# A change to a kernel

A Trainium2 kernel in raw Bass. Each change is traced through the code before it is run; then its result is given, and at the end why.

## The inputs

From the reference program:

~~~python
D_MODEL = 1024
BATCH = 1
SEQ = 256
DEPTH = 2
CONV_DIM = 512
CONV_WIDTH = 3
RET_HEADS = 4
RET_HEAD_DIM = 128
RET_DIM = RET_HEADS * RET_HEAD_DIM
GLA_HEADS = 4
GLA_KEY_HEAD_DIM = 64
GLA_VAL_HEAD_DIM = 128
GLA_KEY_DIM = GLA_HEADS * GLA_KEY_HEAD_DIM
GLA_VAL_DIM = GLA_HEADS * GLA_VAL_HEAD_DIM
GLA_GATE_RANK = 16
GLA_GATE_TAU = 16.0
N_BRANCHES = 3
CHUNK = 64
D_FF = (((8 * D_MODEL + 2) // 3 + 255) // 256) * 256
ROPE_BASE = 10000.0
EPS = 1e-6
IN_COLS = 3 * CONV_DIM + 4 * RET_DIM + 2 * GLA_KEY_DIM + 2 * GLA_VAL_DIM + GLA_GATE_RANK + N_BRANCHES * D_MODEL
GRID_W = 64
CTX_LEN = 256
CONV_K = 31
MLSTM_HEADS = 4
MLSTM_DIM = 1024
MLSTM_HEAD_DIM = MLSTM_DIM // MLSTM_HEADS
MLSTM_CHUNK = 64
M_INIT = -1e30
ATTN_HEADS = 8
ATTN_KV_HEADS = 2
ATTN_GROUP = ATTN_HEADS // ATTN_KV_HEADS
ATTN_HEAD_DIM = 64
ATTN_DIM = ATTN_HEADS * ATTN_HEAD_DIM
KV_DIM = ATTN_KV_HEADS * ATTN_HEAD_DIM
Q_BLOCK = 128
ROPE_THETA = 10000.0
D_FF_2 = 2816
FFN_CONV_K = 3
N_BRANCH = 3
def setup_inputs(seed=0):
    out = dict(first_inputs(seed))
    for name, value in second_inputs(seed + 1).items():
        if name != "x":
            out[name + "_2"] = value
    return out
def setup_inputs(seed=0):
    import zlib
    import numpy as np
    out = dict(_drawn_inputs(seed))
    spreads = {}
    factors = {'ada_b_2': 4.141,
     'norm1_w_2': 8.0,
     'norm2_w_2': 8.0,
     'branch_gate_b_2': 8.0,
     'conv_dw_b_2': 8.0,
     'conv_ln_w_2': 8.0,
     'conv_ln_b_2': 8.0,
     'mlstm_norm_w_2': 8.0,
     'q_norm_w_2': 8.0,
     'k_norm_w_2': 8.0,
     'ffn_conv_b_2': 8.0}
    for name, (base, spread) in spreads.items():
        noise = np.random.default_rng([zlib.crc32(name.encode()), seed]).standard_normal(out[name].shape)
        drawn = base * np.exp(spread * noise) if base else spread * noise
        out[name] = jnp.asarray(drawn.astype(out[name].dtype))
    for name, factor in factors.items():
        out[name] = (out[name] * factor).astype(out[name].dtype)
    return out
~~~

## The kernel

This version passes the check below. Parts that the changes do not touch are left out, as marked.

~~~python
import numpy as np
import concourse.bass as bass
from concourse import mybir
from concourse.alu_op_type import AluOpType as ALU
F32 = mybir.dt.float32
F32R = mybir.dt.float32r
I32 = mybir.dt.int32
ACT = mybir.ActivationFunctionType
AX_X = mybir.AxisListType.X
P = 128
D = 1024
KD = D // P
# ... lines 13 to 19 left out
RH, RD = 4, 128
GH, GK, GV = 4, 64, 128
# ... lines 22 to 64 left out
    at, n = [], l * ADA_LAYER
# ... lines 66 to 82 left out
        self.name, self.array, self.layer, self.rows, self.cols = name, array, layer, rows, cols
# ... lines 84 to 87 left out
def stream_tiles():
    full = list(range(KD))
    out = []
    def put(name, array, layer, cols, rows=None):
        out.append(Tile(name, array, layer, full if rows is None else rows, cols))
    cu, cb, cc, rq, rk, rv, rg, gq, gk, gv, gr, ga, gates = np.cumsum(
        [0, CONV, CONV, CONV, 512, 512, 512, 512, 256, 256, 512, 512, RANK]).tolist()
    for l in range(DEPTH):
# ... lines 96 to 99 left out
        for h in range(RH):
            put("rq", "w_in", l, span(rq + h * P))
            put("rk", "w_in", l, span(rk + h * P))
        for v in range(2):
            put("rv", "w_in", l, span(rv + 256 * v, 256))
# ... lines 105 to 127 left out
    for l in range(DEPTH):
        for step, i in mixer2(l):
# ... lines 130 to 140 left out
            elif step == "branch":
                name, rows = (("w_conv_out_2", 4), ("w_attn_out_2", 4), ("w_mlstm_out_2", KD))[i[0]]
                put("branch", name, l, span(i[1] * P), list(range(rows)))
            elif step in ("mq", "mk", "mo"):
                for j in range(2):
                    put(step, "w_in_2", l, span({"mq": mq, "mk": mk, "mo": mo}[step] + i * MD + j * P))
            elif step == "mv":
                put("mv", "w_in_2", l, span(mv + i * MD, MD))
        for f in range(KD):
            put("out", "w_out_2", l, span(f * P))
        for half in range(2):
            for t in range(half * FF_HALF, (half + 1) * FF_HALF):
                put("fa", "ffn_w_up_2", l, span(t * P))
                put("fg", "ffn_w_up_2", l, span(FF + t * P))
            for f in range(KD):
# ... lines 156 to 163 stand in the diff
        ("mean", 0), ("conv", 1), ("c", 2), ("take", 7), ("conv", 2), ("c", 3), ("gout", 0), ("conv", 3), ("rg", 0),
        ("norm", 0), ("gr", 0), ("split", 0), ("norm", 1)]
def att_pairs(l):
    return [(q, j, T2 if q >= 2 else SEQ) for q in range(0 if l < DEPTH - 1 else 2, 4) for j in range(AG)]
def att_before(l):
    return sum(len(att_pairs(i)) for i in range(l))
GATE_STEPS = [0, 1, 2, 3, 5, 6], [0, 1, 2, 3, 4, 5]
CONV_STEPS = [8, 9, 10, 11, 12, 13, 14, 16], [6, 6, 7, 7, 8, 8, 9, 9]
EARLY = 3
TAPS1 = [0, 6, 11, 16, 21, 26, CONV_K]
def mixer2(l):
    out = [("c", 0), ("c", 1), ("glu", 0), ("c", 2), ("c", 3), ("taps", (0, 0, CONV_K)), ("glu", 2),
           ("q", 0), ("q", 1), ("q", 2), ("q", 3), ("k", 0)]
    fill = [[("v", 0)], [("mg", 0)], [("vturn", 0), ("gturn", 0), ("gate", (0, KD - EARLY))], [("mq", 0), ("glsg", 0)],
            [("mk", 0)], [("mv", 0)], [("gate", (0, KD - 2)), ("gsum", 0), ("gate", (0, KD - 1))]]
# ... lines 179 to 249 left out
def vector_layout():
    at, out = 0, {}
# ... lines 252 to 255 left out
    for l in range(DEPTH):
# ... lines 257 to 259 left out
        put(("ret_gn_w", l), RH)
# ... lines 261 to 280 left out
VEC, N_VEC = vector_layout()
def pack_vectors(inputs):
    vec = np.zeros((P, N_VEC), np.float32)
    def columns(a):
        return np.ascontiguousarray(a.reshape(-1, P).T)
    for key, (at, n) in VEC.items():
        if key == "c":
            both = np.stack([inputs["c_ctx_2"], inputs["c_2"][0]])
            vec[:, at:at + n] = both.reshape(2, KD, P).transpose(2, 1, 0).reshape(P, n)
# ... lines 290 to 292 left out
        if name == "gla_w_a2":
            vec[:RANK, at:at + n] = a
        elif name == "mlstm_gate_b_2":
            vec[:, at:at + n] = np.broadcast_to(a, (P, n))
        elif name in ("q_norm_w_2", "k_norm_w_2"):
            vec[:, at] = np.concatenate([a, a])
        else:
            vec[:, at:at + n] = columns(a)
    return vec
# ... lines 302 to 307 left out
N_DECAY = RH * 3 * P
def constants():
# ... lines 310 to 336 left out
    decay = np.zeros((P, RH, 3, P), np.float32)
    for h in range(RH):
        log_g = np.log(1.0 - 2.0 ** (-5.0 - h))
        for b, off in enumerate((0, P, 0)):
            diff = n + off - p
            decay[:, h, b, :] = np.where(diff >= 0, np.exp(log_g * np.maximum(diff, 0)), 0.0)
# ... lines 343 to 349 left out
        self.engine, self.seen = engine, {}
    def need(self, sem, more=1):
        self.seen[sem.name] = self.seen.get(sem.name, 0) + more
        self.engine.wait_ge(sem, self.seen[sem.name])
# ... lines 354 to 358 left out
        self.engine, self.sem, self.n = engine, sem, 0
    def do(self, instruction):
        instruction.then_inc(self.sem, 1)
        self.n += 1
        return self.n
    def settle(self, n=None):
        self.engine.wait_ge(self.sem, self.n if n is None else n)
# ... lines 366 to 368 left out
class Place:
    def __init__(self):
        self.first_out, self.first_block, self.outs = [], [], []
        self.bank, self.before, last_out = [], [], {}
        out = block = 0
        for t in TILES:
            self.first_out.append(out)
# ... lines 376 to 395 left out
        for i, t in enumerate(TILES):
            b0, b1 = self.first_block[i], self.first_block[i] + t.k * t.wide
            for u in range(b0 // UNIT, (b1 - 1) // UNIT + 1):
                last = UNIT * (u + 1) - 1
                if b0 <= last < b1:
                    if t.wide == 2 or last == b1 - 1:
                        self.free[u] = ("tile", self.first_out[i] + self.outs[i])
# ... lines 403 to 405 left out
PLACE = Place()
FFN2_AT = [next(i for i, t in enumerate(TILES) if t.name == "fa" and t.layer == l) for l in range(DEPTH)]
def load_order():
# ... lines 409 to 412 left out
    def unit_after(i):
        return (PLACE.first_block[i] + TILES[i].k * TILES[i].wide - 1) // UNIT - 1
    order = [(n - RAW - SPLIT, 0, n) for n in range(N_UNITS)]
    for l in range(DEPTH):
# ... lines 417 to 424 left out
        used = [at(place) + (j if place in GATES + FFNS else 0)
                for place, units in enumerate(ADA_AT[l]) for j, _ in enumerate(units)]
# ... lines 427 to 431 left out
def mixer_stack_kernel(nc, stream, vectors, consts, decay, gla_masks, positions, x_in, ctx_in, out):
# ... lines 433 to 454 left out
    vec = sbuf.put("vec", [P, N_VEC])
# ... lines 456 to 475 left out
    dec = e.put("dec", [P, RH, 3 * P])
    gmask = e.put("gmask", [P, len(GLA_LEVELS) + 1, P], I32)
    cos1 = e.put("cos1", [P, SEQ])
    sin1 = e.put("sin1", [P, SEQ])
# ... lines 480 to 487 left out
    rq_raw = r.put("rq_raw", [P, RH, 2, SEQ])
    rqk = r.put("rqk", [P, RH, 2, SEQ])
# ... lines 490 to 506 left out
    silu_r, silu_g = spare_hi[:, 0:RH, 0:SEQ], spare_hi[:, RH:RH + GH, 0:SEQ]
# ... lines 508 to 515 left out
    rv = r.put("rv", [P, 2, RH * RD])
    gv = r.put("gv", [P, 2, GH * GV])
    o_ret = r.put("o_ret", [P, RH, SEQ])
    o_gla = r.put("o_gla", [P, GH, SEQ])
# ... lines 520 to 573 left out
    def v_(name, l, i=0, n=1):
        return vec[:, VEC[name, l][0] + i:VEC[name, l][0] + i + n]
# ... lines 576 to 587 left out
    STAT, X = banks[2], banks[3:8]
# ... lines 589 to 591 left out
    o_rows = [X[4][:, 0:P], STAT[:, 0:P]]
    def ctx_row(k):
        return X[k % 4][:, 0:SEQ]
    half_sum = STAT[:, 0:SEQ]
    def sem(name):
        return nc.alloc_semaphore(name)
    raw_loaded = [sem(f"raw_loaded{i}") for i in range(RAW)]
    ada_loaded = [sem(f"ada_loaded{i}") for i in range(ADA_SLOTS)]
    ada_used = sem("ada_used")
    ada_rows_out = sem("ada_rows_out")
    ada_turned = sem("ada_turned")
    mod_ready = sem("mod_ready")
    hi_ready = sem("hi_ready")
    lo_ready = sem("lo_ready")
    unit_used = sem("unit_used")
# ... lines 607 to 614 stand in the diff
        sem(n) for n in ("eps_ready", "half_ready", "silu_c_ready")]
    x_ready = sem("x_ready")
    sq_tile = sem("sq_tile")
    ctx_squares, ctx_square_sum, ctx_sum, ctx_root, ctx_rows, ctx_hi, ctx_ready = [
        sem(n) for n in ("ctx_squares", "ctx_square_sum", "ctx_sum", "ctx_root", "ctx_rows", "ctx_hi", "ctx_ready")]
    sq_ready, stat_ready, std_ready, inv_ready, inv_spread = [
# ... lines 621 to 628 stand in the diff
        sem(n) for n in ("logit_done", "logit_out", "logit_ln")]
    lev_diff, lev_exp, lev_rows, lev_done, lev_taken = [
        sem(n) for n in ("lev_diff", "lev_exp", "lev_rows", "lev_done", "lev_taken")]
    gla_o_done, gla_o_out = [
        sem(n) for n in ("gla_o_done", "gla_o_out")]
    conv_used = sem("conv_used")
    mean_done, centred = [
        sem(n) for n in ("mean_done", "centred")]
    y_rows, y_hi_done, y_ready = [
        sem(n) for n in ("y_rows", "y_hi_done", "y_ready")]
    merge_used, sum_ready, gate1_ready, ffg_ready = [
        sem(n) for n in ("merge_used", "sum_ready", "gate1_ready", "ffg_ready")]
    merged_rows, merged_hi, merged_ready = [
        sem(n) for n in ("merged_rows", "merged_hi", "merged_ready")]
    ff_rows, ff_hi, ff_ready = [
        sem(n) for n in ("ff_rows", "ff_hi", "ff_ready")]
    cin_used, cy_ready, ln_rows = [
        sem(n) for n in ("cin_used", "cy_ready", "ln_rows")]
    aq_scaled, aq_rot, aq_ready = [
        sem(n) for n in ("aq_scaled", "aq_rot", "aq_ready")]
    av_turned, av_out = [
        sem(n) for n in ("av_turned", "av_out")]
    a_score, a_neg, a_exp, a_prob = [
        sem(n) for n in ("a_score", "a_neg", "a_exp", "a_prob")]
    a_turned, a_pt, a_o_done, a_o_hi, a_o_out = [
        sem(n) for n in ("a_turned", "a_pt", "a_o_done", "a_o_hi", "a_o_out")]
    mg_turned, pre_ready, lsg_ln, lsg_ready = [
        sem(n) for n in ("mg_turned", "pre_ready", "lsg_ln", "lsg_ready")]
    fsum_done, gcol_ready, rows_turned, rows_ready = [
        sem(n) for n in ("fsum_done", "gcol_ready", "rows_turned", "rows_ready")]
    m_score, m_score_out, mx_done = [
        sem(n) for n in ("m_score", "m_score_out", "mx_done")]
    w_arg, w_exp, w_ready, m_acc = [
        sem(n) for n in ("w_arg", "w_exp", "w_ready", "m_acc")]
    em_in, em_out, m_taken = [
        sem(n) for n in ("em_in", "em_out", "m_taken")]
    head_root, head_scaled, head_turned, head_lows = [
        sem(n) for n in ("head_root", "head_scaled", "head_turned", "head_low")]
    merge2_used = sem("merge2_used")
    fc_mid, fc_rows, fc_gate = [
        sem(n) for n in ("fc_mid", "fc_rows", "fc_gate")]
    ff2_rows, ff2_hi, ff2_ready = [
        sem(n) for n in ("ff2_rows", "ff2_hi", "ff2_ready")]
    dve_chain, act_chain = [
        sem(n) for n in ("dve_chain", "act_chain")]
# ... lines 674 to 678 left out
        if tile < 2:
            if c0:
                return [(SEQ, T2)], None
            return ([(0, T2)] if tile == 1 else [(0, P), (SEQ, T2)]), own
        return [(SEQ, own + P)], own
    ORDER = {0: [0, 1, 2, 3], 1: [1, 0, 3, 2]}
    def fins_before(l, h, d):
        return sum(2 * MH * (4 if i < DEPTH - 1 else 2) for i in range(l)) + (2 * h + d) * (4 if l < DEPTH - 1 else 2)
    def hull(ranges):
        return ranges[0][0], ranges[-1][1]
    with nc.Block() as block:
        @block.sync
        def _(sp):
            for i in range(X_PIECES):
                tiles = slice(i * KD // X_PIECES, (i + 1) * KD // X_PIECES)
# ... lines 694 to 700 stand in the diff
                sp.dma_start(raw[:, unit % RAW, :], stream[ADA_UNITS + unit]).then_inc(raw_loaded[unit % RAW], 16)
            def load_modulation(unit):
                l, i, slot = unit // ADA_LAYER, unit % ADA_LAYER, unit % ADA_SLOTS
                if i >= ADA_SLOTS:
                    sp.wait_ge(ada_used, unit - ADA_SLOTS + 1)
                else:
                    sp.wait_ge(y_rows, 2 * RH * l + (RH if slot < ADA_SLOTS - 1 else 2 * RH))
                    sp.wait_ge(gla_o_out, GH * (l + 1))
                sp.dma_start(ada_raw[slot], stream[unit].rearrange("p (a n) -> p a n", n=SEQ))\
# ... lines 710 to 715 stand in the diff
            sp.dma_start(pos_i[:, :], positions).then_inc(tables_loaded, 16)
            sp.dma_start(xs[:, :, 0:SEQ], ctx_in).then_inc(ctx_loaded, 16)
            for kind, n in LOADS:
                if kind:
                    load_modulation(n)
                elif n >= RAW:
                    load(n)
            for k in range(KD):
                sp.wait_ge(tile_out, PLACE.first_out[len(TILES) - KD + k] + 1)
                sp.dma_start(out[:, k, :], xs[:, k, SEQ:T2]).then_inc(stored, 16)
            sp.wait_ge(stored, 16 * KD)
        @block.gpsimd
        def _(pool):
            step = RAW * SPLIT
            def low_part(unit, ordinal):
# ... lines 731 to 742 left out
        def _(pe):
# ... lines 744 to 749 left out
            def bank_of(n):
                if PLACE.before[n]:
                    pe.wait_ge(tile_out, PLACE.before[n])
                return banks[PLACE.bank[n]]
            def product(x, c0, c1, count=1, fresh=None, late=None, more=1):
                for i_tile in range(count):
                    t, n, b = TILES[at["tile"]], PLACE.first_out[at["tile"]], PLACE.first_block[at["tile"]]
                    acc = bank_of(n)[:, c0:c1]
# ... lines 758 to 773 left out
            def product_halves(x, c0, c1, count=1, fresh=None, more=1):
                for i_tile in range(count):
                    t, n, b = TILES[at["tile"]], PLACE.first_out[at["tile"]], PLACE.first_block[at["tile"]]
                    acc = bank_of(n)
# ... lines 778 to 801 left out
            def keep_busy(acc, count):
                for _ in range(count):
                    nc.tensor.matmul(acc[:, 0:2 * P], ident, cst[:, 0:2 * P], start=True, stop=True)
            def side_by_side(x, c0, c1, count, fresh, halves=False, spare=0):
                first = at["tile"]
                assert all(PLACE.first_block[first + i] % UNIT == 0 and TILES[first + i].k == KD for i in range(count))
                accs = [bank_of(PLACE.first_out[first + i]) for i in range(count)]
                keep_busy(accs[0], spare)
                for k in range(KD):
                    E.need(fresh)
                    for i, acc in enumerate(accs):
                        u = PLACE.first_block[first + i] // UNIT
# ... lines 814 to 828 left out
            def values(first, count=1):
                for _ in range(count):
                    t, n, b = TILES[at["tile"]], PLACE.first_out[at["tile"]], PLACE.first_block[at["tile"]]
                    for i in range(PLACE.outs[at["tile"]]):
                        acc = bank_of(n + i)[:, 0:2 * P]
# ... lines 834 to 861 left out
            def spread_inverse(bank, c0, c1):
                E.need(inv_ready)
                for j in range(c0 // P, c1 // P):
                    last = nc.tensor.matmul(bank[:, j * P:(j + 1) * P], inv_col[:, j:j + 1].to_broadcast([P, P]), ident,
# ... lines 866 to 876 left out
            def norm_sums(c0, c1, bank, units=(), spread_bank=None, spare=0):
                stat_free()
                keep_busy(bank, spare)
                for unit in units[:-3]:
                    modulation_unit(unit)
                for k in range(KD):
                    E.need(sq_ready)
                    last = token_sums(bank, work[:, k, :], c0, c1, k == 0, k == KD - 1)
                    if k % 2 and k // 2 < len(units[-3:]):
                        modulation_unit(units[-3:][k // 2])
# ... lines 887 to 917 left out
                for unit in ADA_AT[l][place]:
                    modulation_unit(unit)
                if (l, place) in TURN_AT:
                    turn_modulation(TURN_AT[l, place])
            pe.wait_ge(ones_loaded, 16)
            c0, c1 = LAT
            for l in range(DEPTH):
                norm_sums(c0, c1, X[4], ADA_AT[l - 1][MID2] if l else ())
                if l:
                    modulation_at(l - 1, PRE2)
                pe.wait_ge(cst_loaded, 16)
                outs = {}
                for step, i in MIX1:
                    if step in ("g", "r", "c", "rg", "gr"):
                        n = {"g": 5, "r": 2, "c": 3, "rg": RH, "gr": GH}[step]
# ... lines 933 to 938 stand in the diff
                    elif step == "diag" or step == "take":
                        if step == "take":
                            E.need(lev_rows)
                            E.need(lev_taken)
                        else:
                            pe.wait_ge(tile_out, outs["g"])
                            if l:
                                turn_modulation(MODS * l - 1)
                        for h, j in [(h, j) for i_pair in range(2) for j in range(2) for h in (2 * i_pair, 2 * i_pair + 1)]:
                            if step == "take" and i == 0 and j:
                                continue
                            rows = slice(GK * (h % 2), GK * (h % 2) + GK)
                            q = gqk[rows, 0, h // 2, :] if step == "diag" else q_dec[rows, h // 2, :]
                            k = gqk[rows, 1, h // 2, :] if step == "diag" else k_dec[rows, h // 2, :]
                            if step == "take" and i == 0:
                                c, k, q = h // 2 * P, k[:, 0:P], q[:, P:SEQ]
                            else:
                                c, k, q = (h // 2 * 2 + j) * P, k[:, j * P:(j + 1) * P], q[:, j * P:(j + 1) * P]
# ... lines 957 to 962 stand in the diff
                                                    start=True, stop=True)
                        last.then_inc(logit_done, 1)
                    elif step == "rot":
                        pe.wait_ge(tile_out, outs["r", i])
# ... lines 967 to 980 stand in the diff
                            .then_inc(score_done, 1)
                    elif step == "mix":
                        pe.wait_ge(tile_out, outs["rv"])
                        pe.wait_ge(ret_a_ready, RH * l + i + 1)
                        if i:
                            pe.wait_ge(ret_o_out, RH * l + i)
                        o = X[4][:, 0:SEQ]
                        nc.tensor.matmul(o, rv[:, 0, i * P:(i + 1) * P], ret_a[:, 0:SEQ], start=True, stop=False)
                        nc.tensor.matmul(o[:, P:SEQ], rv[:, 1, i * P:(i + 1) * P], ret_a[:, SEQ:SEQ + P],
                                         start=False, stop=True).then_inc(ret_o_done, 1)
                    elif step == "mean":
                        pe.wait_ge(ret_o_out, RH * (l + 1))
                        for j in range(2):
                            nc.tensor.matmul(X[3 * j][:, :], ones, o_ret[:, 2 * j:2 * j + 2, :], start=True, stop=True)\
                                .then_inc(mean_done, 1)
# ... lines 996 to 1008 left out
                    outs[step] = outs[step, i] = PLACE.first_out[at["tile"]]
# ... lines 1010 to 1039 left out
            for l in range(DEPTH):
# ... lines 1041 to 1047 left out
                for step, i in mixer2(l):
# ... lines 1049 to 1087 left out
                    elif step == "gsum":
# ... lines 1089 to 1091 left out
                        for d, own in enumerate(("upto", "from")):
                            logs = lsg[:, :, 8 * d + MH:8 * d + 2 * MH]
                            for n, (j, a, b) in enumerate(wholes[d]):
                                nc.tensor.matmul(sums[:, a:b, d, :], ones,
                                                 logs[:, j:j + 1, :].to_broadcast([P, b - a, MH]), start=n == 0,
# ... lines 1097 to 1168 left out
                    elif step == "mmax":
                        h, d = i
                        n_head = l * MH + h
                        head = ident[0:MH, h:h + 1].to_broadcast([MH, P])
# ... lines 1173 to 1176 left out
                    elif step == "acc":
                        h, d, n = i
                        n_head = l * MH + h
                        if n == 0 and d == 0:
                            pe.wait_ge(tile_out, outs["mv", h])
                            pe.wait_ge(m_score_out, 4 * n_head + 4)
                            if h:
                                pe.wait_ge(y_rows, DEPTH * (RH + GH) + 2 * n_head)
# ... lines 1185 to 1210 left out
                    outs[step, i] = PLACE.first_out[at["tile"]]
                projected(hl, l, c0, merged_ready, True)
                for half in range(2):
                    E.seen[tile_out.name] = PLACE.first_out[at["tile"]]
# ... lines 1215 to 1222 left out
        def _(act):
# ... lines 1224 to 1226 left out
            def split_through(u):
                while at["unit"] <= min(u, N_UNITS - 1):
                    n = at["unit"]
                    act.wait_ge(raw_loaded[n % RAW], 16 * (n // RAW + 1))
                    if n >= SPLIT:
                        kind, count = PLACE.free[n - SPLIT]
                        act.wait_ge(tile_done if kind == "tile" else unit_used, count)
                    nc.scalar.activation(w_hi[:, n % SPLIT, :], raw[:, n % RAW, :], ACT.Copy).then_inc(hi_ready, 1)
                    at["unit"] += 1
            def next_tile():
                i = at["tile"]
                first, t = PLACE.first_block[i], TILES[i]
                last = (first + t.k * t.wide - 1) // UNIT
                split_through(first // UNIT + SPLIT - 1 if t.wide == 2 else last + SPLIT - 1)
                at["tile"] += 1
                at["freed"] = last
                return PLACE.first_out[i]
            def split_freed(count=1):
                split_through(min(at["unit"] + count - 1, at["freed"] + SPLIT))
            def take(dst, c0, c1, func=ACT.Copy, scale=1.0, bias=0.0):
                n = next_tile()
                E.need(tile_done)
                src = banks[PLACE.bank[n]][:dst.shape[0], c0:c1]
# ... lines 1250 to 1252 left out
            def take_values(dst, v):
                n = next_tile()
                for i in range(PLACE.outs[at["tile"] - 1]):
                    E.need(tile_done)
                    nc.scalar.activation(dst[:, i, v * 2 * P:(v + 1) * 2 * P], banks[PLACE.bank[n + i]][:, 0:2 * P],
# ... lines 1258 to 1262 left out
                    if updated:
                        E.need(x_ready)
                    else:
                        act.wait_ge(x_loaded[k * X_PIECES // KD], 16)
                    square(k, xs, c0, c1, sq_ready)
            def root(c0, c1, n, dst=sd, preload=True):
                if preload:
                    nc.scalar.preload_act_table(ACT.Sqrt)
                E.need(stat_ready)
                nc.scalar.activation(dst[:, c0:c1], STAT[:, c0:c1], ACT.Sqrt, bias=eps[:, 0:1], scale=1.0 / n)\
                    .then_inc(std_ready, 1)
            def token_roots(bank, c0, c1, n=D):
                E.need(stat_ready)
                cols = slice(c0 // P, c1 // P)
# ... lines 1277 to 1284 stand in the diff
                for k in range(KD):
                    for i in range(c0 // SEQ, 2):
                        E.need(norm_rows)
                        part = slice(i * SEQ, (i + 1) * SEQ)
                        nc.scalar.activation(h_hi[:, k, part], work[:, k, part], ACT.Identity,
                                             bias=mod[:, l, 3 * n * KD + k, i:i + 1]).then_inc(hi_done, 1)
            def square_rows(with_ctx=False):
                c0, c1 = LAT
                nc.scalar.preload_act_table(ACT.Sqrt)
                if with_ctx:
                    act.wait_ge(ctx_loaded, 16)
                    act.wait_ge(ff_rows, NFF * DEPTH)
                    for k in range(KD):
                        square(k, xs, 0, SEQ, ctx_squares)
                for f in range(KD - 1):
# ... lines 1300 to 1315 left out
                last = banks[PLACE.bank[n]][:, 0:SEQ]
# ... lines 1317 to 1323 left out
            def square_update(c0, c1, next_norm):
                if next_norm:
                    nc.scalar.preload_act_table(ACT.Sqrt)
                outs = []
                for f in range(KD + 1):
                    if f < KD:
                        outs.append(next_tile())
                        E.later(tile_done, 1)
                    if next_norm and f:
                        act.wait_ge(tile_out, outs[f - 1] + 1)
                        square(f - 1, xs, c0, c1, sq_tile)
            nc.scalar.preload_act_table(ACT.Sqrt)
            E.need(eps_ready)
            c0, c1 = LAT
            for l in range(DEPTH):
# ... lines 1339 to 1345 stand in the diff
                def square_heads(o, i):
                    nc.scalar.activation(o_sq[:, i, :], o[:, 2 * i:2 * i + 2, :], ACT.Square).then_inc(sq_ready, 1)
                for step, i in MIX1:
                    if step == "g":
                        for j in range(2):
                            take(gqk[:, 0, j, :], c0, c1, scale=GK ** -0.5)
                            take(gqk[:, 1, j, :], c0, c1)
                        take(ga_t[:, :], c0, c1)
                    elif step == "r":
                        take(rq_raw[:, i, 0, :], c0, c1, scale=RD ** -0.5)
                        take(rq_raw[:, i, 1, :], c0, c1)
                    elif step == "rv":
                        take_values(rv, i)
                    elif step == "gv":
                        take_values(gv, i)
                    elif step == "c":
                        if i >= 2:
                            act.wait_ge(conv_used, 4 * l + i - 1)
                        for j in range(3):
                            take(conv_in[:, i % 2, j, :], c0, c1)
                    elif step == "rg":
                        for j in range(RH):
                            take(silu_r[:, j, :], c0, c1, ACT.Silu)
                            if j == 1:
                                E.need(centred)
                                square_heads(o_ret, 0)
                    elif step == "gr":
                        for j in range(GH):
                            take(silu_g[:, j, :], c0, c1, ACT.Silu)
                            if j == 1:
                                E.need(centred)
                                square_heads(o_ret, 1)
                    elif step == "logit":
                        act.wait_ge(vec_loaded, 16)
                        split_freed()
# ... lines 1381 to 1391 left out
                        split_through(at["unit"])
                        if l == 0:
                            E.need(trig_args)
                            nc.scalar.activation(sin1[:, :], ang[:, :], ACT.Sin)
                            nc.scalar.activation(cos1[:, :], ang2[:, :], ACT.Sin).then_inc(trig_done, 1)
                            at_c = VEC["c"][0]
                            nc.scalar.activation(silu_c[:, :, :], vec[:, at_c:at_c + 2 * KD], ACT.Silu)\
                                .then_inc(silu_c_ready, 1)
                    elif step == "diff":
                        split_freed()
                        E.need(lev_diff)
                        C.do(nc.scalar.activation(gdec[:, :, :], gdec[:, :, :], ACT.Abs))
                        C.settle()
                        nc.scalar.activation(gdec[:, :, :], gdec[:, :, :], ACT.Exp, scale=-1.0 / GTAU)\
                            .then_inc(lev_exp, 1)
                    elif step == "mix":
                        split_freed()
# ... lines 1409 to 1415 stand in the diff
                                .then_inc(gla_o_out, 1)
                    elif step == "norm":
                        root(0, T2, RD)
                    elif step == "split":
                        for j in range(2):
                            split_y(4 + 2 * i + j, o_ret[:, 2 * i + j, :])
                def merged(f):
                    E.need(merged_rows)
                    nc.scalar.activation(y1_hi[:, f, :], mix[:, f, c0:c1], ACT.Copy, scale=0.5).then_inc(merged_hi, 1)
                for b in range(3):
                    for f in range(KD):
                        if b:
                            on_sum(gate1[:, f % 2, :], ACT.Tanh, 0.5, gate1_ready)
                            next_tile()
                            E.later(tile_done, 1)
                        else:
                            if f >= 2:
                                act.wait_ge(merge_used, KD * l + f - 1)
                            take(gate1[:, f % 2, :], c0, c1, ACT.Tanh, scale=0.5)
                            take(branch1[:, f % 2, :], 0, SEQ)
# ... lines 1436 to 1444 stand in the diff
                                square_heads(o_gla, 1)
                        elif b == 0 and f in (2, 4):
                            for j in range(2):
                                split_y(8 + f - 2 + j, o_gla[:, f - 2 + j, :])
                merged(KD - 1)
                square_rows()
                token_roots(STAT, c0, c1)
                squares_of_x(c0, c1)
                token_roots(X[4], c0, c1)
                split_norm(c0, c1)
                for t in range(NFF + 1):
                    if t < NFF:
                        on_sum(ff_g[:, t % 2, :], ACT.Silu, 1.0, ffg_ready)
                        next_tile()
                        E.later(tile_done, 1)
# ... lines 1460 to 1465 left out
            for l in range(DEPTH):
# ... lines 1467 to 1474 left out
                for step, i in mixer2(l):
                    if step == "c":
                        if i >= 2:
                            act.wait_ge(cin_used, 4 * l + i - 1)
                        take(cin[:, i % 2, 0, cols], c0, T2, scale=0.5)
                        take(cin[:, i % 2, 1, cols], c0, T2, ACT.Tanh, scale=0.5)
                    elif step == "q":
                        take(aq[:, i, cols], c0, T2)
                    elif step == "k":
                        take(aq[:, AG, :], 0, T2)
                    elif step == "v":
                        take(av_t[:, :], 0, T2)
                    elif step == "mg":
                        take(mg_t[:, :], 0, T2)
                    elif step == "mq":
                        for j in range(2):
                            take(mqk[:, j, cols], c0, T2)
                    elif step == "mk":
                        for j in range(2):
                            take(mqk[:, 2 + j, :], 0, T2, scale=MD ** -0.5)
                    elif step == "mv":
                        take_values(mv, 0)
                    elif step == "mo":
                        if i:
                            act.wait_ge(head_lows, (2 * MH - 1) * l + 2 * i)
                        for j in range(2):
                            take(smo[:, j, cols], c0, T2, ACT.Tanh, scale=0.5)
                    elif step == "gate":
# ... lines 1503 to 1507 left out
                        take(gate_rows(b, f)[:, cols], c0, T2, ACT.Tanh, scale=0.5, bias=half_b[:, l, i_bias:i_bias + 1])
                    elif step == "branch":
# ... lines 1510 to 1513 left out
                        take(branch_sb[:, f % 2, cols], c0, T2, scale=0.5)
# ... lines 1515 to 1609 left out
                for half in range(2):
                    n0 = NFF * l + FF_HALF * half
                    gate_rows2 = []
                    for t in range(FF_HALF + 2):
                        if t < FF_HALF:
                            if t >= 2:
                                act.wait_ge(ff2_rows, n0 + t - 1)
                            for j in range(2):
                                n, i = next_tile(), j * NFF + half * FF_HALF + t
                                E.need(tile_done)
                                if l < DEPTH - 1:
                                    rows = banks[PLACE.bank[n]][:, :]
# ... lines 1622 to 1638 left out
        def _(dve):
# ... lines 1640 to 1678 left out
            def add_halves(dst):
                n = E.later(tile_out, 1) - 1
                dve.wait_ge(tile_done, n + 1)
                V.reduce_sum(dst, both_halves(banks[PLACE.bank[n]]), AX_X).then_inc(tile_out, 1)
                return n + 1
            def set_gains(l):
                for n in range(2):
                    C.do(V.scalar_tensor_tensor(gain[:, n, :, :], mod[:, l, (3 * n + 1) * KD:(3 * n + 2) * KD, :], 1.0,
                                                v_(("norm1_w_2", "norm2_w_2")[n], l, 0, KD).unsqueeze(2)
                                                .to_broadcast([P, KD, 2]), ADD, MUL))
# ... lines 1689 to 1775 left out
                last.then_inc(trig_args, 1)
            def take_modulation(part):
                dve.wait_ge(ada_used, KD * (part + 1))
                V.tensor_copy(ada_rows, X[1 + part % 3][:, 0:ADA_COLS]).then_inc(ada_rows_out, 1)
            def add_modulation(part):
                l, i = part // MODS, part % MODS * KD
                dve.wait_ge(ada_turned, part + 1)
                turned = X[4][:, 0:2 * P].rearrange("p (c j r) -> p j c r", c=2, j=4)[:, :, :, 0:2]
                bias = v_("ada_b_2", l, i, KD).rearrange("p (j c) -> p j c", c=2).unsqueeze(3).to_broadcast([P, 4, 2, 2])
                V.tensor_tensor(mod[:, l, i:i + KD, :].rearrange("p (j c) s -> p j c s", c=2), turned, bias, ADD)\
                    .then_inc(mod_ready, 1)
            def modulation_at(l, place):
                if (l, place) in MOD_AT:
                    add_modulation(MOD_AT[l, place])
                if (l, place) in ROWS_AT:
# ... lines 1791 to 1802 stand in the diff
                    return gmask[:, level, :].unsqueeze(1).unsqueeze(1).to_broadcast([P, 2, 2, P])
                def blocks_of(bank):
                    return bank[:, :].rearrange("p (h j n) -> p h j n", h=2, j=2)
                def head_norm(o, i, name):
                    inverse_root(0, T2)
                    for h in (2 * i, 2 * i + 1):
                        C.do(V.scalar_tensor_tensor(o[:, h, :], o[:, h, :], v_(name, l, h),
                                                    sd[:, h % 2 * SEQ:(h % 2 + 1) * SEQ], MUL, MUL))
                    C.settle()
                    for h in (2 * i, 2 * i + 1):
                        gate = (silu_r if o is o_ret else silu_g)[:, h, :]
                        V.tensor_tensor(o[:, h, :], o[:, h, :], gate, MUL).then_inc(y_rows, 1)
                def head_low(o, i, first):
                    for h in (2 * i, 2 * i + 1):
                        E.need(y_hi_done)
# ... lines 1818 to 1820 left out
                for step, i in MIX1:
                    if step in ("g", "r", "rv", "gv", "c", "rg", "gr"):
                        n = {"g": 5, "r": 2, "rv": 2, "gv": 2, "c": 3, "rg": RH, "gr": GH}[step]
                        outs[step] = outs[step, i] = E.later(tile_out, n)
                    elif step == "diag":
                        dve.wait_ge(tables_loaded, 16 * 3)
# ... lines 1827 to 1830 left out
                        C.settle()
                        E.need(lev_done)
                        for odd in range(2):
                            last = V.copy_predicated(g_acc[:, odd::2, 0::2, :], pairs(len(GLA_LEVELS)),
                                                     blocks_of(X[1 + odd]))
                        last.then_inc(lev_taken, 1)
                        dve.wait_ge(lev_taken, N_LEV * l + 1)
                        if l == 0:
                            dve.wait_ge(cst_loaded, 16)
                            rotation_angles()
                    elif step == "rot":
                        dve.wait_ge(tile_out, outs["r", i])
                        if l == 0 and i == 0:
                            E.need(trig_done)
                        C.do(V.tensor_tensor(rqk[:, i, :, :], rq_raw[:, i, :, :],
# ... lines 1846 to 1854 stand in the diff
                        if i or l:
                            E.need(ret_o_done)
                        V.tensor_tensor(ret_a[:, :], X[3][:, 0:3 * P], dec[:, i, :], MUL).then_inc(ret_a_ready, 1)
                    elif step == "gates":
                        E.need(logit_out)
                        E.need(logit_ln)
                        C.do(V.memset(k_dec[:, 0, :], 1.0))
                        C.do(V.scalar_tensor_tensor(logit[:, :, :], logit[:, :, :], 0.0, gdec[:, :, :], ALU.min, SUB))
                        C.settle()
                        for j in range(2):
                            C.do(V.tensor_tensor_scan(g_cum[:, j, :], k_dec[:, 0, :], logit[:, j, :], 0.0, MUL, ADD))
                        C.settle()
                    elif step == "diff":
                        m = ([P] + GLA_LEVELS)[i]
                        blocks = g_cum[:, :, :].rearrange("p a (b t) -> p (a b) t", t=2 * m)
                        middle = blocks[:, :, m - 1:m].to_broadcast([P, 2 * SEQ // (2 * m), 2 * m])
# ... lines 1871 to 1878 left out
                    elif step == "take":
# ... lines 1880 to 1927 left out
                for b in range(3):
                    for f in range(KD):
# ... lines 1930 to 1939 left out
                        if b == 0:
# ... lines 1941 to 1945 left out
                            if f in (1, 3):
                                head_norm(o_gla, f // 2, "gla_gn_w")
                            elif f in (2, 4):
                                head_low(o_gla, f // 2 - 1, 8)
# ... lines 1950 to 1994 left out
            def add_gated(part_of_mod, l, c0, first_tile, next_norm):
                for f in range(KD):
                    n = PLACE.first_out[first_tile + f]
                    E.later(tile_out, 1)
                    dve.wait_ge(tile_done, n + 1)
                    for i in range(1 if l == DEPTH - 1 and f == KD - 1 else 2):
# ... lines 2001 to 2005 left out
                        last = V.scalar_tensor_tensor(xs[:, f, part], banks[PLACE.bank[n]][:, acc],
# ... lines 2007 to 2017 left out
            dve.wait_ge(ctx_loaded, 16)
            dve.wait_ge(x_ready, 2 * KD * DEPTH)
            tapped = {}
            for l in range(DEPTH):
# ... lines 2022 to 2036 left out
                for step, i in mixer2(l):
# ... lines 2038 to 2079 left out
                    elif step == "gturn":
                        E.need(mg_turned)
                        V.tensor_tensor(pre[:, :, :], X[4][:, 64:128].rearrange("p (t g) -> p t g", g=16),
                                        v_("mlstm_gate_b_2", l, 0, 16).unsqueeze(1).to_broadcast([P, 4, 16]), ADD)\
# ... lines 2084 to 2246 left out
                for half in range(2):
                    first_tile = FFN2_AT[l] + half * (2 * FF_HALF + KD)
                    gate_rows2 = []
                    for t in range(FF_HALF + 2):
                        if t < FF_HALF:
                            b = t % 2
                            for j in range(2):
                                if l < DEPTH - 1:
                                    n = E.later(tile_out, 1) - 1
                                    rows = banks[PLACE.bank[n]][:, :]
                                else:
# ... lines 2258 to 2260 left out
                                    C.do(V.reduce_sum(rows, both_halves(banks[PLACE.bank[n]]), AX_X))
# ... lines 2262 to 2288 left out
def kernel(**inputs):
# ... lines 2290 to 2295 left out
    arrays = {
        "stream": pack_weights(inputs),
        "vectors": pack_vectors(inputs),
# ... lines 2299 to 2312 left out
~~~

## The check

Each version is built for the chip and then run in the instruction-level simulator with its race detector on. The run must end, and the outputs must be finite and agree with the reference within bounds. A version can fail by a data race, a semaphore race, a deadlock, NaN or inf, wrong values, a read of memory that it has not written, or a refusal by the build. The simulator fills memory that was never written with NaN and refuses most reads of bytes that still belong to an earlier tile.

## Change 1, to the kernel above

~~~diff
--- before.py
+++ after.py
@@ -156,8 +156,8 @@
                 put("fd", "ffn_w_down_2", l, span(f * P), span(half * FF_HALF, FF_HALF))
     return out
 MIX1 = [("g", 0), ("diag", 0), ("r", 0), ("logit", 0), ("r", 1), ("gates", 0), ("diff", 0), ("rot", 0), ("r", 2),
-        ("rot", 1), ("rows", 0), ("diff", 1), ("r", 3), ("rot", 2), ("take", 0), ("rows", 1), ("diff", 2),
-        ("rv", 0), ("rot", 3), ("take", 1), ("rows", 2), ("diff", 3), ("score", 0), ("rv", 1), ("take", 2),
+        ("rows", 0), ("diff", 1), ("r", 3), ("rot", 1), ("take", 0), ("rows", 1), ("diff", 2), ("rv", 0),
+        ("rot", 2), ("take", 1), ("rows", 2), ("diff", 3), ("score", 0), ("rv", 1), ("rot", 3), ("take", 2),
         ("rows", 3), ("diff", 4), ("score", 1), ("mix", 0), ("gv", 0), ("take", 3), ("rows", 4), ("diff", 5),
         ("score", 2), ("mix", 1), ("gv", 1), ("take", 4), ("rows", 5), ("diff", 6), ("score", 3), ("mix", 2),
         ("c", 0), ("take", 5), ("rows", 6), ("diff", 7), ("mix", 3), ("conv", 0), ("c", 1), ("take", 6), ("rows", 7),
@@ -607,8 +607,8 @@
     tile_done = sem("tile_done")
     tile_out = sem("tile_out")
     x_loaded = [sem(f"x_loaded{i}") for i in range(X_PIECES)]
-    ctx_loaded, vec_loaded, ones_loaded, cst_loaded, tables_loaded, stored = [
-        sem(n) for n in ("ctx_loaded", "vec_loaded", "ones_loaded", "cst_loaded", "tables_loaded", "stored")]
+    ctx_loaded, norm_loaded, vec_loaded, ones_loaded, cst_loaded, tables_loaded, stored = [
+        sem(n) for n in ("ctx_loaded", "norm_loaded", "vec_loaded", "ones_loaded", "cst_loaded", "tables_loaded", "stored")]
     trig_args, trig_done = [
         sem(n) for n in ("trig_args", "trig_done")]
     eps_ready, half_ready, silu_c_ready = [
@@ -621,8 +621,8 @@
         sem(n) for n in ("sq_ready", "stat_ready", "std_ready", "inv_ready", "inv_spread")]
     norm_rows, hi_done, h_ready = [
         sem(n) for n in ("norm_rows", "hi_done", "h_ready")]
-    rot_done, qk_ready = [
-        sem(n) for n in ("rot_done", "qk_ready")]
+    rot_done, rot_used, qk_ready = [
+        sem(n) for n in ("rot_done", "rot_used", "qk_ready")]
     score_done, ret_a_ready, ret_o_done, ret_o_out = [
         sem(n) for n in ("score_done", "ret_a_ready", "ret_o_done", "ret_o_out")]
     logit_done, logit_out, logit_ln = [
@@ -694,7 +694,7 @@
                 sp.dma_start(xs[:, tiles, SEQ:T2], x_in[:, tiles, :]).then_inc(x_loaded[i], 16)
                 if i == 0:
                     sp.dma_start(cst[:, 0:2 * P], consts[:, 0:2 * P]).then_inc(ones_loaded, 16)
-            sp.dma_start(vec[:, :], vectors).then_inc(vec_loaded, 16)
+            sp.dma_start(vec[:, 0:KD], vectors[:, 0:KD]).then_inc(norm_loaded, 16)
             def load(unit):
                 if unit >= RAW:
                     sp.wait_ge(lo_ready, unit - RAW + 1)
@@ -710,6 +710,7 @@
                     .then_inc(ada_loaded[slot], 16)
             for unit in range(RAW):
                 load(unit)
+            sp.dma_start(vec[:, KD:], vectors[:, KD:]).then_inc(vec_loaded, 16)
             sp.dma_start(cst[:, 2 * P:], consts[:, 2 * P:]).then_inc(cst_loaded, 16)
             sp.dma_start(dec[:, :, :], decay.rearrange("p (h n) -> p h n", h=RH)).then_inc(tables_loaded, 16)
             sp.dma_start(gmask[:, :, :], gla_masks.rearrange("p (h n) -> p h n", n=P)).then_inc(tables_loaded, 16)
@@ -933,6 +934,8 @@
                         if step == "g" and l:
                             side_by_side(hl, c0, c1, 2, h_ready)
                             n -= 2
+                        if step == "g" and not l:
+                            keep_busy(bank_of(PLACE.first_out[at["tile"]]), 5)
                         product(hl, c0, c1, n, fresh=h_ready if step == "g" and not l else None)
                     elif step in ("rv", "gv"):
                         values(c0)
@@ -957,6 +960,8 @@
                             last = nc.tensor.matmul(X[1 + h % 2][:, c:c + P], k, q, start=True, stop=True)
                         last.then_inc(lev_done, 1)
                     elif step == "logit":
+                        if l == 0:
+                            pe.wait_ge(vec_loaded, 16)
                         for j in range(2):
                             last = nc.tensor.matmul(X[0][:, j * SEQ:(j + 1) * SEQ],
                                                     v_("gla_w_a2", l, j * P, P)[0:RANK, :], ga_t[:, :],
@@ -967,14 +972,13 @@
                         if i == 0:
                             pe.wait_ge(logit_out, l + 1)
                         else:
-                            E.need(qk_ready)
+                            pe.wait_ge(rot_used, RH * l + i)
                         nc.tensor.matmul(X[0][:, :], c_("rot_ret"), rq_raw[:, i, :, :], start=True, stop=True)\
                             .then_inc(rot_done, 1)
                     elif step == "score":
                         q, k = rqk[:, i, 0, :], rqk[:, i, 1, :]
-                        if i == 0:
-                            E.need(qk_ready)
-                        else:
+                        E.need(qk_ready)
+                        if i:
                             pe.wait_ge(ret_a_ready, RH * l + i)
                         nc.tensor.matmul(X[3][:, 0:SEQ], k[:, 0:P], q, start=True, stop=True)
                         nc.tensor.matmul(X[3][:, SEQ:SEQ + P], k[:, P:SEQ], q[:, P:SEQ], start=True, stop=True)\
@@ -1277,8 +1281,10 @@
                 sums = bank[:, :].rearrange("p (j n) -> p j n", n=P)[:, cols, 0]
                 nc.scalar.activation(root_col[:, cols], sums, ACT.Sqrt, bias=eps[:, 0:1], scale=1.0 / n)\
                     .then_inc(std_ready, 1)
-            def split_norm(c0, c1):
+            def split_norm(c0, c1, units=()):
                 for k in range(KD):
+                    if k in units:
+                        split_through(units[k])
                     E.need(norm_rows)
                     nc.scalar.activation(h_hi[:, k, c0:c1], work[:, k, c0:c1], ACT.Copy).then_inc(hi_done, 1)
             def split_shifted(n, l, c0):
@@ -1339,7 +1345,7 @@
                 squares_of_x(c0, c1, updated=l > 0)
                 token_roots(X[4], c0, c1)
                 split_through(0)
-                split_norm(c0, c1)
+                split_norm(c0, c1, units={} if l else {2: 1, 5: 2})
                 def split_y(b, rows):
                     E.need(y_rows)
                     nc.scalar.activation(y1_hi[:, b, :], rows, ACT.Copy).then_inc(y_hi_done, 1)
@@ -1409,7 +1415,6 @@
                         E.need(ret_o_done)
                         nc.scalar.activation(o_ret[:, i, :], X[4][:, 0:SEQ], ACT.Copy).then_inc(ret_o_out, 1)
                     elif step == "gout":
-                        split_freed()
                         for h in range(GH):
                             E.need(gla_o_done)
                             nc.scalar.activation(o_gla[:, h, :], X[1 if h % 2 else 4][:, 0:SEQ], ACT.Copy)\
@@ -1436,9 +1441,9 @@
                         if b == 2 and f:
                             merged(f - 1)
                         if b == 0 and f == 0:
+                            square_heads(o_gla, 0)
                             for j in range(2, RH):
                                 split_y(4 + j, o_ret[:, j, :])
-                            square_heads(o_gla, 0)
                         if b == 0 and f in (1, 3):
                             root(0, T2, GV)
                             if f == 1:
@@ -1791,12 +1796,14 @@
                     take_modulation(ROWS_AT[l, place])
             for i in range(X_PIECES):
                 dve.wait_ge(x_loaded[i], 16)
-            dve.wait_ge(vec_loaded, 16)
+            dve.wait_ge(norm_loaded, 16)
             c0, c1 = LAT
             for l in range(DEPTH):
                 if l:
                     dve.wait_ge(x_ready, 2 * KD * l)
                 norm1("norm_mix_pre", l)
+                if l == 0:
+                    dve.wait_ge(vec_loaded, 16)
                 both = [P, 2, SEQ]
                 outs = {}
                 def pairs(level):
@@ -1846,9 +1853,9 @@
                                              cos1[:, :].unsqueeze(1).to_broadcast(both), MUL))
                         E.need(rot_done)
                         C.settle()
-                        C.do(V.tensor_tensor(rq_raw[:, i, :, :], X[0][:, :].rearrange("p (a n) -> p a n", a=2),
-                                             sin1[:, :].unsqueeze(1).to_broadcast(both), MUL))
-                        C.settle()
+                        V.tensor_tensor(rq_raw[:, i, :, :], X[0][:, :].rearrange("p (a n) -> p a n", a=2),
+                                        sin1[:, :].unsqueeze(1).to_broadcast(both), MUL).then_inc(rot_used, 1)
+                        dve.wait_ge(rot_used, RH * l + i + 1)
                         V.tensor_tensor(rqk[:, i, :, :], rqk[:, i, :, :], rq_raw[:, i, :, :], ADD).then_inc(qk_ready, 1)
                     elif step == "score":
                         E.need(score_done)
~~~

### Trace

1. The hunks, in order.
 - MIX1: rot 1, 2 and 3 move later, and rot 3 falls behind score 0.
 - Semaphores `norm_loaded` and `rot_used` are added.
 - SP: the `vec` load is split. Columns 0:KD (0:8) raise `norm_loaded`. The rest raise `vec_loaded` after the first RAW unit loads.
 - PE: `keep_busy` with 5 matmuls before layer 0's first product, a `vec_loaded` wait at logit, rot i waits `rot_used`, and every score needs `qk_ready`.
 - ACT: `split_norm` gets `{2: 1, 5: 2}` in layer 0, gout loses `split_freed`, and `square_heads(o_gla, 0)` moves ahead of two `split_y` calls.
 - DVE: `norm_loaded` before norm1, `vec_loaded` after it in layer 0, and the sine product raises `rot_used` instead of the chain.

2. MIX1 tile order. Without rot, the old and new lists both read g, diag, r0, logit, r1, gates, diff0, r2, rows0, diff1, r3, take0, rows1, diff2, rv0, take1, rows2, diff3, score0, rv1, take2. The weight tiles keep their order, so stream units, `PLACE` and `outs` still match. ACT has no rot branch in the printed lines, so its sequence there does not move.

3. Can PE overwrite X[0] before DVE has read it? Rot 0 waits `logit_out >= l+1`, as before. Rot i waits `rot_used >= 4*l+i`. In layer 0, rot 1 waits 1, rot 2 waits 2 and rot 3 waits 3. In layer 1 they wait 5, 6 and 7. The increment hangs on the DVE multiply that reads X[0], so bank 3 is free at that value.

4. Is the DVE chain still whole? The cosine product goes through `C.do`, then come `E.need(rot_done)` and `C.settle()`. The sine product overwrites `rq_raw[:, i]` after `rot_done`, so PE has finished reading it. The add then waits `rot_used >= 4*l+i+1`: 1 and 4 for the first and last trips of layer 0, 8 for the last of layer 1. That covers the same-engine read after write. The Trainium skill's VectorE page says program order alone does not make such a read safe; here the wait does. `C.n` counts only `do` calls, so dropping one leaves it consistent.

5. `qk_ready` on PE. Before, rots 1 to 3 needed one each and score 0 one, four per layer. Now scores 0 to 3 need one each, again four. Score i therefore waits 4*l+i+1, just the add for head i. Rot 3 may follow score 0, because score 0 reads only `rqk[:, 0]`. Score 1 needs head 1, done long before. Later scores also keep `ret_a_ready` for X[3].

6. Can the moved steps deadlock? PE runs diag, logit, rot0, rot1, take0, rot2, take1, score0, rv1, rot3, take2. DVE keeps the same relative order, with the diff and rows work between. DVE score 0 waits `score_done` 1, which PE raises before it waits for rot 3's `rot_used` 3, given by DVE at rot 2, earlier still. In layer 1 score 0 also needs `ret_o_done` from layer 0's last mix. No cycle. The mean product overwrites X[0] only after `ret_o_out >= 4*(l+1)`, behind all four scores and so all rots.

7. Who writes `vec` before each read? Norm1 of layer 0 reads `norm_mix_pre`, and `norm_loaded` covers columns 0:8. `vector_layout` starts at 0 and puts per-layer entries before `ret_gn_w`; the line that puts `norm_mix_pre` is left out. The name `norm_loaded` and the width KD fit it being the first put, but that cannot be confirmed. After norm1, DVE waits `vec_loaded`. PE's first printed read, `gla_w_a2` at logit, has its own wait. ACT waits in its logit step, before bias and `silu_c` reads. The two DMAs touch disjoint columns and have separate semaphores. The later load sits behind RAW loads that do not wait, so it always issues.

8. `keep_busy` before the first g product. `ident` and `cst[:, 0:2P]` are behind `ones_loaded` and `cst_loaded`, both already waited on PE. It writes columns 0:256 of the first tile's bank, after `bank_of`. It does not wait for `h_ready`, so could DVE still be reading a norm row there? Layer 0's sums use X[4]; the default spread bank and `PLACE.bank[0]` are in left-out lines. Nothing printed puts the spread in a tile bank. The product follows on the same queue, where the Trainium skill's PSUM page says matmuls complete in program order, and it starts its own group.

9. `split_norm`: k=2 splits unit 1, k=5 splits unit 2. Could unit 2 block? `split_through` waits for a freed unit only when n >= SPLIT. With SPLIT 2, unit 2 would need unit 0 freed, which needs every `h_hi` row, and ACT would still be at k=5: a deadlock. SPLIT is left out. With SPLIT of 3 or more, only `raw_loaded` is waited. The wide tiles free all their units at tile end, so the ring must hold a whole wide tile at once, which does not fix its depth. The values 1 and 2 look like RAW-1 as the limit. `at["unit"]` carries the progress, so `next_tile` repeats nothing.

10. gout without `split_freed`. The c3 takes before it already split through last+SPLIT-1, and PE's gout consumes no new weight unit. The first rg take calls `next_tile`, which catches up before waiting. No printed wait is starved.

11. `square_heads(o_gla, 0)` earlier. Does its write of `o_sq[:, 0]` meet PE's read for o_ret? ACT's norm 0 needs `stat_ready`, after PE read that slot. Is `o_gla` complete? ACT wrote it in gout, then raised `sq_ready` in rg. PE's sums followed that, and ACT waited `stat_ready`. The queue is strict FIFO in the Trainium skill's TensorE page, so this round trip covers gout. The `sq_ready` order is unchanged, and no printed branch makes `split_y`'s `y_rows` depend on the move in reverse.

12. Weighing. No printed line gives a fault. The riskiest new access is DVE's read of the norm columns before the bulk of `vec` lands, closed by `norm_loaded` if those columns are the first KD. Next is the early split of unit 2, which depends on SPLIT. The rot reordering is closed by `rot_used` and the per-score `qk_ready`. The forecast is a pass.

Verdict before the run: it passes the check (chance of passing: 85 in 100).

### Result

The version passed the check. It also gave the right result on a Trainium2 chip.

## Why change 1 passed

A near version failed with a data race:

~~~text
PsumBankConflict: PSUM bank conflict (core 0): PE WRITE(bank3) and the earlier DVE READ(bank3) both use PSUM bank 3, partitions 0-31, and nothing orders them: the earlier instruction is DVE instruction #439 and engine PE is only synchronized with DVE instructions through #437.
Prior Instruction I-24311 : DVE TensorTensor wait:S[dve_chain]>=123 out=[dt.float32@rq_raw_74_set:[[2048, 128], [1, 512]]] in=[dt.float32@bank3_set:[[512, 128], [1, 512]], dt.float32@sin1_66_set:[[256, 128], [0, 2], [1, 256]]] op=AluOpType.mult  update:S[rot_used]++1
[cut]
~~~

From that version to this one:

~~~diff
--- before.py
+++ after.py
@@ -973,5 +973,5 @@
                             pe.wait_ge(logit_out, l + 1)
                         else:
-                            E.need(rot_used)
+                            pe.wait_ge(rot_used, RH * l + i)
                         nc.tensor.matmul(X[0][:, :], c_("rot_ret"), rq_raw[:, i, :, :], start=True, stop=True)\
                             .then_inc(rot_done, 1)
~~~

The easiest break was PE's rewrite of `X[0]`, which is `banks[3]`, before DVE had read the previous rotation out of it. In this version that DVE multiply raises `rot_used`, and PE waits `pe.wait_ge(rot_used, RH * l + i)`: 1, 2, 3 in layer 0 and 5, 6, 7 in layer 1.

DVE raises `rot_used` four times per layer, but only the three rotations with i > 0 wait on it, because rotation 0 waits `logit_out`. In the near version `E.need(rot_used)` adds one per wait, so it asks 1, 2, 3 and then 4, 5, 6. The value 4 was already reached in layer 0, so layer 1's rotation 1 is not held behind rotation 0's read.

The message names that kind of pair: a PE write to bank3 against the DVE multiply by `sin1` that reads bank3 and carries `update:S[rot_used]++1`, with PE synchronized only through #437 while the read is #439. Likely this is layer 1's rotation 0, since the message prints neither layer nor head.

The deciding count comes from the code. That the unordered pair is a bank conflict comes from the message, and the Trainium skill's PSUM page agrees that the same bank and quadrant must be guarded.

The trace in hindsight. The forecast was right. Step 3 decided it: its waits 1, 2, 3 and 5, 6, 7 recount correctly, and they skip exactly the value 4 that the near version would ask for. Step 5's four-per-layer count of `qk_ready` also holds, as does step 4's final value 8. Steps 7, 8 and 9 rested partly on left-out lines: the place of `norm_mix_pre` in `vec`, the bank of the first tile and of the norm's spread, and the value of SPLIT. The pass settles that none of these fails the check, and the correct chip result agrees for the runs made.

To carry over. When a running-count wait is used on a semaphore, compare increments with waits per layer: if in every layer one trip raises it without advancing the running count, the count falls behind, here from the second layer on, and an absolute target such as `RH * l + i` keeps it aligned.
